# A change to a kernel

A Trainium2 kernel in Tile for eight cores. Each change is traced through the code before it is run; then its result is given, and at the end why.

## The inputs

From the reference program:

~~~python
D_MODEL = 1024
BATCH = 1
SEQ = 1024
DEPTH = 1
GRID_W = 64
NA_HEAD_DIM = 64
NA_WIDTH = D_MODEL // 2
NA_HEADS = NA_WIDTH // NA_HEAD_DIM
NA_WIN_ROWS = 8
NA_WIN_COLS = 16
LRU_WIDTH = D_MODEL // 2
LRU_BLOCKS = 8
LRU_BLOCK_W = LRU_WIDTH // LRU_BLOCKS
LRU_C = 8.0
CONV_W = 4
FNET_WIDTH = D_MODEL // 2
FNET_GROUPS = 4
FNET_GROUP_W = FNET_WIDTH // FNET_GROUPS
N_BRANCH = 3
IN_COLS = 3 * NA_WIDTH + 2 * LRU_WIDTH + FNET_WIDTH
N_EXPERTS = 32
N_EXPERT_GROUPS = 8
EXPERTS_PER_GROUP = N_EXPERTS // N_EXPERT_GROUPS
TOP_K = 2
D_EXPERT = D_MODEL // 2
MOE_BLOCK = 128
EPS = 1e-6
kernel_name = "hybrid_na_rglru_fnet_moe_encoder"
_drawn_inputs = setup_float32
def setup_float32(seed: int = 0) -> dict:
    key = jax.random.key(0)
    ks = jax.random.split(key, 32)
    L, D = DEPTH, D_MODEL
    f32 = jnp.float32
    def nrm(k, shape, fan_in, s=1.0):
        return jax.random.normal(k, shape, f32) * (s * fan_in ** -0.5)
    def small(k, shape, s=0.02):
        return jax.random.normal(k, shape, f32) * s
    u_lam = jax.random.uniform(ks[16], (L, 2, LRU_WIDTH), f32, minval=0.9, maxval=0.999)
    a_lam = u_lam ** (1.0 / LRU_C)
    lru_lambda = jnp.log(a_lam) - jnp.log1p(-a_lam)
    return {
        "x": jax.random.normal(ks[0], (BATCH, SEQ, D), f32),
        "c": jax.random.normal(ks[1], (BATCH, D), f32),
        "ada_w": nrm(ks[2], (L, D, 6 * D), D, 0.5),
        "ada_b": small(ks[3], (L, 6 * D)),
        "norm_mix_g": 1.0 + small(ks[4], (L, D), 0.05),
        "norm_ffn_g": 1.0 + small(ks[5], (L, D), 0.05),
        "w_in": nrm(ks[6], (L, D, IN_COLS), D),
        "w_branch_gate": nrm(ks[7], (L, D, N_BRANCH * D), D),
        "b_branch_gate": small(ks[8], (L, N_BRANCH * D)),
        "na_rpb": small(ks[9], (L, NA_HEADS, 2 * NA_WIN_ROWS - 1, 2 * NA_WIN_COLS - 1), 0.1),
        "lru_conv_w": nrm(ks[10], (L, CONV_W, LRU_WIDTH), CONV_W),
        "lru_conv_b": small(ks[11], (L, LRU_WIDTH)),
        "lru_w_r": nrm(ks[12], (L, 2, LRU_BLOCKS, LRU_BLOCK_W, LRU_BLOCK_W), LRU_BLOCK_W),
        "lru_b_r": small(ks[13], (L, 2, LRU_WIDTH)),
        "lru_w_i": nrm(ks[14], (L, 2, LRU_BLOCKS, LRU_BLOCK_W, LRU_BLOCK_W), LRU_BLOCK_W),
        "lru_b_i": small(ks[15], (L, 2, LRU_WIDTH)),
        "lru_lambda": lru_lambda,
        "w_proj_na": nrm(ks[17], (L, NA_WIDTH, D), NA_WIDTH),
        "w_proj_lru": nrm(ks[18], (L, LRU_WIDTH, D), LRU_WIDTH),
        "w_proj_fnet": nrm(ks[19], (L, FNET_WIDTH, D), FNET_WIDTH),
        "w_out": nrm(ks[20], (L, D, D), D),
        "w_router": nrm(ks[21], (D, N_EXPERTS), D),
        "router_bias": small(ks[22], (N_EXPERTS,), 0.01),
        "w_exp_gate": nrm(ks[23], (L, N_EXPERTS, D, D_EXPERT), D),
        "w_exp_up": nrm(ks[24], (L, N_EXPERTS, D, D_EXPERT), D),
        "w_exp_down": nrm(ks[25], (L, N_EXPERTS, D_EXPERT, D), D_EXPERT),
        "final_g": 1.0 + small(ks[26], (D,), 0.05),
    }
def setup_float32(seed=0):
    import zlib
    import numpy as np
    out = dict(_drawn_inputs(seed))
    spreads = {}
    factors = {'b_branch_gate': 5.615, 'na_rpb': 7.632, 'lru_b_r': 29.321, 'lru_b_i': 8.0}
    for name, (base, spread) in spreads.items():
        noise = np.random.default_rng([zlib.crc32(name.encode()), seed]).standard_normal(out[name].shape)
        drawn = base * np.exp(spread * noise) if base else spread * noise
        out[name] = __import__('jax').numpy.asarray(drawn.astype(out[name].dtype))
    for name, factor in factors.items():
        out[name] = (out[name] * factor).astype(out[name].dtype)
    return out
def setup_inputs():
    return {k: jnp.asarray(v).astype(jnp.bfloat16) for k, v in setup_float32(0).items()}
~~~

## The kernel

This version passes the check below. Parts that the changes do not touch are left out, as marked.

~~~python
import numpy as np
import ml_dtypes
import concourse.bass as bass
from concourse import mybir
from concourse.kernels.custom_comms.mesh import (
    tile_mesh_allgather_device,
    tile_mesh_alltoall_device,
    tile_mesh_reducescatter_device,
)
BF = mybir.dt.bfloat16
F32 = mybir.dt.float32
I32 = mybir.dt.int32
U32 = mybir.dt.uint32
ALU = mybir.AluOpType
AF = mybir.ActivationFunctionType
AX = mybir.AxisListType
GRP = [list(range(8))]
ALL = ("core_a", "core_b", "hbm")
NEG = -1e30
_TAP = None
def tap(nc, name, ap):
    if _TAP is not None:
        _TAP(nc, name, ap)
def input_shard_spec():
    return {
        "ada_w": (None, None, ALL),
# ... lines 27 to 35 left out
    }
def _consts():
    bf = ml_dtypes.bfloat16
    c = {}
# ... lines 40 to 67 left out
    misc = np.zeros((128, 640))
# ... lines 69 to 82 left out
def kernel(tc, ins, outs):
    nc = tc.nc
    out = outs[0]
    pid = nc.sync.partition_id()
    K = {k: nc.inline_tensor(v, name="cst_" + k) for k, v in _consts().items()}
    V, S, T, G = nc.vector, nc.scalar, nc.tensor, nc.gpsimd
    queue = []
    def load(o, i, depth=3):
        d = nc.sync.dma_start(out=o, in_=i)
        queue.append(d)
        if len(queue) > depth:
            tc.add_manual_dep(
                d.ins, queue[-1 - depth].ins.name,
                mybir.DependencyInfo(mybir.DependencyClass.Sync, mybir.DependencyReason.DATA),
                reason="paced loads")
        return d
    with tc.sbuf_pool(name="persist", bufs=1) as P, \
         tc.psum_pool(name="ps", bufs=1) as PS, \
         tc.tile_pool(name="dr", bufs=1, space=bass.MemoryType.DRAM) as DR:
        def pa(name, shape=None, dt=F32):
            return PS.tile(shape or [128, 512], dt, tag="a", bufs=4, name=name)
        def pb(name):
            return PS.tile([128, 2, 512], F32, tag="b", bufs=2, name=name)
        u2d = DR.tile([1024, 1024], BF, name="u2d")
        ypart = DR.tile([1024, 1024], BF, name="ypart")
        wg = P.tile([128, 4, 8, 512], BF, name="wg")
        wu = P.tile([128, 4, 8, 512], BF, name="wu")
        wd = P.tile([128, 4, 4, 1024], BF, name="wd")
        wgf = wg[:].rearrange("p j k f -> p (j k f)")
        wuf = wu[:].rearrange("p j k f -> p (j k f)")
# ... lines 113 to 115 left out
        junks = (wgf[:, 14336:15360], wgf[:, 15360:16384])
        uT = wuf[:, 0:8192].rearrange("p (k t) -> p k t", k=8)
# ... lines 118 to 120 left out
        win = wdf[:, 8192:10752].rearrange("p (k f) -> p k f", k=8)
        wbg = wdf[:, 10752:13824].rearrange("p (k i f) -> p k i f", k=8, i=3)
        wvz = wdf[:, 13824:15360].rearrange("p (k f) -> p k f", k=8)
        wfn = wdf[:, 15360:16384].rearrange("p (k f) -> p k f", k=8)
        eps = P.tile([128, 1], F32, name="eps")
        V.memset(eps[:], 1e-6)
        prow1 = P.tile([14, 128], BF, name="prow1")
        load(prow1[0:8, :], ins["c"][0].rearrange("(k p) -> k p", p=128), 9)
        load(prow1[8:14, :], ins["ada_b"][0].rearrange("(k p) -> k p", p=128), 9)
        ident = P.tile([128, 128], BF, name="ident")
        load(ident[:], K["ident"][:, :], 9)
# ... lines 132 to 137 left out
        misc = P.tile([128, 640], BF, name="misc")
        ltri, ones, iota, iota64 = misc[:, 0:128], misc[:, 128:256], misc[:, 256:384], misc[:, 512:640]
        prow2 = P.tile([27, 128], BF, name="prow2")
        G.dma_start(out=prow2[0:8, :], in_=ins["norm_mix_g"][0].rearrange("(k p) -> k p", p=128))
        G.dma_start(out=prow2[8:16, :], in_=ins["norm_ffn_g"][0].rearrange("(k p) -> k p", p=128))
        G.dma_start(out=prow2[19:23, :].rearrange("r (h f) -> r h f", h=2), in_=ins["lru_conv_w"][0].unsqueeze(1).to_broadcast([4, 2, 64]))
        G.dma_start(out=prow2[23:24, :].rearrange("r (h f) -> r h f", h=2), in_=ins["lru_conv_b"][0:1, :].unsqueeze(1).to_broadcast([1, 2, 64]))
        G.dma_start(out=prow2[24:25, :].rearrange("r (h f) -> r h f", h=2), in_=ins["lru_b_r"][0:1])
        G.dma_start(out=prow2[25:26, :].rearrange("r (h f) -> r h f", h=2), in_=ins["lru_b_i"][0:1])
        G.dma_start(out=prow2[26:27, :].rearrange("r (h f) -> r h f", h=2), in_=ins["lru_lambda"][0:1])
        M_ = tc.tile_pool(name="mid", bufs=1)
        M = M_.__enter__()
        wpr = M.tile([128, 3, 4, 1024], BF, name="wpr")
        wout = M.tile([128, 8, 1024], BF, name="wout")
        rg = M.tile([128, 8, 3, 128], BF, name="rg")
        r3 = M.tile([128, 3, 4, 128], BF, name="r3")
        L_ = tc.tile_pool(name="lru", bufs=1)
        L = L_.__enter__()
        bd = L.tile([31, 127], BF, name="bd")
        G.dma_start(out=bd[:], in_=K["bd"][:, :])
        rpb = L.tile([15, 31], BF, name="rpb")
        G.dma_start(out=rpb[:], in_=ins["na_rpb"][0, 0])
        wmask = L.tile([64, 64], BF, name="wmask")
        G.dma_start(out=wmask[:], in_=K["wmask"][:, :])
        dmask = L.tile([128, 128], BF, name="dmask")
        G.dma_start(out=dmask[:], in_=K["dmask"][:, :])
        wri = L.tile([128, 2, 128], BF, name="wri")
# ... lines 165 to 169 left out
        csw = L.tile([128, 128], BF, name="csw")
# ... lines 171 to 174 left out
        for i, base in enumerate((0, 1536, 512, 2048, 1024)):
            load(win[:, :, 64 * i:64 * i + 64], wv[:, :, bass.ds(pid * 64 + base, 64)], 5)
        load(prow2[16:19, :], ins["b_branch_gate"][0].rearrange("(k c) -> k c", k=3)[:, bass.ds(pid * 128, 128)], 5)
        load(misc[:], K["misc"][:, :], 5)
        for k, src in ((ct, "ct"), (stt, "stt")):
            for i in range(2):
# ... lines 181 to 186 left out
        xo = P.tile([128, 1024], BF, name="xo")
# ... lines 188 to 190 left out
        wrt = P.tile([128, 8, 32], BF, name="wrt")
        load(wrt[:], ins["w_router"].rearrange("(k p) f -> p k f", p=128))
        rbias = P.tile([128, 32], BF, name="rbias")
        load(rbias[:], ins["router_bias"][:].unsqueeze(0).to_broadcast([128, 32]))
        rvb = P.tile([128, 8, 2, 3, 2], BF, name="rvb")
        for b in range(2):
            load(rvb[:, :, b, 2, :], K["rv"][:, :, :], 5)
        fing = P.tile([128, 1024], BF, name="fing")
# ... lines 199 to 201 left out
        pc1 = P.tile([128, 14], F32, name="pc1")
        V.tensor_copy(pc1[:], pcp[:, 0:14])
        cth = P.tile([128, 8], F32, name="cth")
# ... lines 205 to 207 left out
        cs2 = P.tile([128, 8, 2], BF, name="cs2")
# ... lines 209 to 214 left out
        mod = P.tile([128, 6], F32, name="mod")
        V.tensor_reduce(mod[:], mp[:, 0:12].rearrange("p (m t) -> p m t", t=2), AX.X, ALU.add)
        V.tensor_tensor(mod[:], mod[:], pc1[:, 8:14], ALU.add)
        modg = P.tile([128, 48], F32, name="modg")
        tile_mesh_allgather_device(tc, modg[:].rearrange("p (r m) -> p r m", r=8), mod[:], "R p f -> S p R f", replica_groups=GRP)
        pcp2 = pa("pcp2", [128, 64], BF)
        T.transpose(pcp2[:, 0:27], prow2[:], ident[0:27, 0:27])
        pc = P.tile([128, 27], F32, name="pc")
        V.tensor_copy(pc[:], pcp2[:, 0:27])
        gmix, gffn, bbg = pc[:, 0:8], pc[:, 8:16], pc[:, 16:19]
        gsm = P.tile([128, 8], F32, name="gsm")
        V.scalar_tensor_tensor(gsm[:], modg[:, 8:16], 1.0, gmix, ALU.add, ALU.mult)
        shm = modg[:, 0:8]
        ss = P.tile([128, 8], F32, name="ss")
        rst = P.tile([128, 8], F32, name="rst")
        for r in range(8):
            if r % 2 == 0:
                S.activation(junks[0], x[:, r], AF.Square, accum_out=ss[:, r:r + 1])
            else:
                V.scalar_tensor_tensor(junks[1], x[:, r], 1.0, x[:, r], ALU.mult, ALU.mult, accum_out=ss[:, r:r + 1])
            S.activation(rst[:, r:r + 1], ss[:, r:r + 1], AF.Sqrt, scale=1.0 / 1024, bias=eps[:])
            V.reciprocal(rst[:, r:r + 1], rst[:, r:r + 1])
            V.tensor_scalar(x[:, r], x[:, r], rst[:, r:r + 1], None, ALU.mult)
            tp = pa("tp", [128, 1024], BF)
            for k in range(8):
                T.transpose(tp[:, 128 * k:128 * k + 128], x[:, r, 128 * k:128 * k + 128], ident[:])
            dst = uT[:, :, 128 * r:128 * r + 128]
            if r % 2 == 0:
                V.tensor_copy(dst, tp[:].rearrange("p (k t) -> p k t", k=8))
            else:
                S.copy(dst, tp[:].rearrange("p (k t) -> p k t", k=8))
        for hf in range(2):
            for k in range(8):
                us = uT[:, k, 512 * hf:512 * hf + 512]
                V.tensor_scalar(us, us, gsm[:, k:k + 1], shm[:, k:k + 1], ALU.mult, ALU.add)
        qx = L.tile([128, 1028], BF, name="qx")
        V.memset(qx[:, 0:2], 0.0)
        V.memset(qx[:, 1026:1028], 0.0)
        kz = L.tile([128, 1024], BF, name="kz")
        G.memset(kz[64:128, :], 0.0)
        gy = L.tile([128, 1024], BF, name="gy")
        for hf in range(2):
            for b in range(2):
                pp = pa("pp")
                for k in range(8):
                    T.matmul(pp[:], lhsT=win[:, k, 128 * b:128 * b + 128], rhs=uT[:, k, 512 * hf:512 * hf + 512], start=(k == 0), stop=(k == 7))
                if b == 0:
                    V.tensor_scalar(qx[0:64, 2 + 512 * hf:514 + 512 * hf], pp[0:64, :], 0.125, None, ALU.mult)
                    S.copy(qx[64:128, 2 + 512 * hf:514 + 512 * hf], pp[64:128, :])
                else:
                    V.tensor_copy(kz[0:64, 512 * hf:512 * hf + 512], pp[0:64, :])
                    S.activation(gy[64:128, 512 * hf:512 * hf + 512], pp[64:128, :], AF.Gelu_apprx_tanh)
        wft = wgf[:, 8192:9216].rearrange("p (k f) -> p k f", k=8)
        tp = pa("tp", [128, 1024], BF)
        for k in range(8):
            T.transpose(tp[:, 128 * k:128 * k + 128], wfn[:, k, :], ident[:])
        V.tensor_copy(wgf[:, 8192:9216], tp[:])
        for h2 in range(2):
            wp = pa("wp")
            for k in range(4):
                T.matmul(wp[:, 128 * k:128 * k + 128], lhsT=wft[:, 4 * h2 + k, :], rhs=csw[:], start=True, stop=True)
            V.tensor_copy(wvz[:, 4 * h2:4 * h2 + 4, 64:192], wp[:].rearrange("p (k f) -> p k f", k=4))
        V.tensor_copy(wvz[:, :, 0:64], win[:, :, 256:320])
        rpp = pa("rpp", [128, 64], BF)
        T.transpose(rpp[0:31, 0:15], rpb[:], ident[0:15, 0:15])
        rpt = L.tile([31, 15], BF, name="rpt")
# ... lines 281 to 284 left out
        g = L.tile([128, 14, 64], BF, name="g")
# ... lines 286 to 291 left out
        gm = L.tile([128, 9, 64], BF, name="gm")
# ... lines 293 to 295 left out
        dj = L.tile([128, 4, 128], BF, name="dj")
        for j in range(4):
            G.tensor_scalar(dj[:, j], dmask[:], pc[:, 19 + j:20 + j], None, ALU.mult)
        bri = L.tile([128, 2], F32, name="bri")
        V.tensor_scalar(bri[:], pc[:, 24:26], 0.5, None, ALU.mult)
        sp = L.tile([128, 4], F32, name="sp")
# ... lines 302 to 309 left out
        xc = L.tile([128, 1024], BF, name="xc")
        for hf in range(2):
# ... lines 312 to 320 left out
        for gi, dst in enumerate((thr, thi)):
# ... lines 322 to 325 left out
        S.activation(a, thr, AF.Exp, scale=sp[:, 2:3], bias=sp[:, 2:3])
        S.activation(tn, thr, AF.Tanh, scale=sp[:, 3:4], bias=sp[:, 3:4])
# ... lines 328 to 333 left out
        yl = L.tile([128, 1024], BF, name="yl")
# ... lines 335 to 339 left out
        def branch_in(i, src):
            d = DR.tile([512, 128], BF, name="rd%d" % i)
            tile_mesh_alltoall_device(tc, d[:], src.rearrange("p (s f) -> p s f", s=8), "R p S f -> S (R p) f", replica_groups=GRP)
            G.dma_start(out=r3[:, i], in_=d[:].rearrange("(k p) t -> p k t", p=128))
        branch_in(1, yl[64:128, :])
        v = L.tile([128, 8, 64], BF, name="v")
        zz = L.tile([128, 8, 4, 64], BF, name="zz")
        for t in range(8):
            pv = pa("pv")
            for k in range(8):
                T.matmul(pv[:, 0:192], lhsT=uT[:, k, 128 * t:128 * t + 128], rhs=wvz[:, k, :], start=(k == 0), stop=(k == 7))
            S.copy(v[:, t], pv[:, 0:64])
            V.tensor_copy(zz[:, t, 0:2, :], pv[:, 64:128].unsqueeze(1).to_broadcast([128, 2, 64]))
            V.tensor_scalar(zz[:, t, 2, :], pv[:, 128:192], -1.0, None, ALU.mult)
            S.copy(zz[:, t, 3, :], pv[:, 128:192])
        gt = L.tile([128, 8, 3, 128], BF, name="gt")
        bbh = L.tile([128, 3], F32, name="bbh")
        V.tensor_scalar(bbh[:], bbg, 0.5, None, ALU.mult)
        def gates(i, hf):
            pp = pa("pp")
            for k in range(8):
                T.matmul(pp[:], lhsT=wbg[:, k, i, :], rhs=uT[:, k, 512 * hf:512 * hf + 512], start=(k == 0), stop=(k == 7))
            S.activation(gt[:, 4 * hf:4 * hf + 4, i, :], pp[:].rearrange("p (s t) -> p s t", s=4), AF.Tanh, scale=0.5, bias=bbh[:, i:i + 1])
        def attend(j):
            mid = 2 <= j <= 5
            kb = 128 * (j - 2) if mid else (0 if j < 2 else 512)
            nk = 576 if mid else 512
            bias = gm[:] if mid else g[:, {0: 6, 1: 4, 6: 2, 7: 0}[j]:{0: 14, 1: 12, 6: 10, 7: 8}[j], :]
            bias = bias.rearrange("p r c -> p (r c)")
            sp_ = pb("sp_")
            spf = sp_[:].rearrange("p a f -> p (a f)")
            for o, n in ((0, 512), (512, 64))[:2 if mid else 1]:
                T.matmul(spf[:, o:o + n], lhsT=qx[:, 2 + 128 * j:130 + 128 * j], rhs=kz[:, kb + o:kb + o + n], start=True, stop=False)
                T.matmul(spf[:, o:o + n], lhsT=ident[:], rhs=bias[:, o:o + n], start=False, stop=True)
            nm = L.tile([128, 3], F32, tag="nm", bufs=3, name="nm")
            V.tensor_reduce(nm[:, 0:1], spf[:, 0:nk], AX.X, ALU.max, negate=True)
            pe = L.tile([128, 576], BF, tag="pe", bufs=3, name="pe")
            S.activation(pe[:, 0:nk], spf[:, 0:nk], AF.Exp, bias=nm[:, 0:1], accum_out=nm[:, 1:2])
            V.reciprocal(nm[:, 2:3], nm[:, 1:2])
            V.tensor_scalar(pe[:, 0:nk], pe[:, 0:nk], nm[:, 2:3], None, ALU.mult)
            pt_ = pa("pt_", [128, 1024], BF)
            for b in range(4):
                T.transpose(pt_[:, 128 * b:128 * b + 128], pe[:, 128 * b:128 * b + 128], ident[:])
            if mid:
                T.transpose(pt_[0:64, 512:640], pe[:, 512:576], ident[:])
            pt = L.tile([128, 640], BF, tag="pt", bufs=3, name="pt")
            V.tensor_copy(pt[:, 0:512], pt_[:, 0:512])
            if mid:
                S.copy(pt[0:64, 512:640], pt_[0:64, 512:640])
            po = pa("po")
            for b in range(4):
                T.matmul(po[0:64, 0:128], lhsT=v[:, kb // 128 + b, :], rhs=pt[:, 128 * b:128 * b + 128], start=(b == 0), stop=(b == 3 and not mid))
            if mid:
                T.matmul(po[0:64, 0:128], lhsT=v[0:64, kb // 128 + 4, :], rhs=pt[0:64, 512:640], start=False, stop=True)
            S.copy(ya[:, 128 * j:128 * j + 128], po[0:64, 0:128])
# ... lines 395 to 406 left out
        attend(0)
        attend(1)
        for q in range(6):
            gates(q // 2, q % 2)
            attend(q + 2)
        branch_in(0, ya)
        tile_mesh_alltoall_device(tc, rg[:].rearrange("p r i t -> p r (i t)"), gt[:].rearrange("p r i t -> p r (i t)"), replica_groups=GRP)
        for j in range(4):
            for src, w in (("w_exp_gate", wg), ("w_exp_up", wu)):
                for q in range(2):
                    load(w[:, j, 4 * q:4 * q + 4], ins[src][0, bass.ds(pid + 8 * j, 1)].rearrange("o (k p) f -> p (o k) f", p=128)[:, 4 * q:4 * q + 4])
        for j in range(4):
            for q in range(2):
                load(wd[:, j, 2 * q:2 * q + 2], ins["w_exp_down"][0, bass.ds(pid + 8 * j, 1)].rearrange("o (k p) f -> p (o k) f", p=128)[:, 2 * q:2 * q + 2])
        mc = P.tile([128, 32], F32, name="mc")
        V.tensor_scalar(mc[:, 0:8], modg[:, 16:24], 0.5, None, ALU.mult)
        V.tensor_copy(mc[:, 8:16], modg[:, 24:32])
        V.scalar_tensor_tensor(mc[:, 16:24], modg[:, 32:40], 1.0, gffn, ALU.add, ALU.mult)
        V.tensor_copy(mc[:, 24:32], modg[:, 40:48])
        mhl = P.tile([128, 64], BF, name="mhl")
        V.tensor_copy(mhl[:, 0:32], mc[:])
        V.tensor_tensor(mhl[:, 32:64], mc[:], mhl[:, 0:32], ALU.subtract)
        mtp = pa("mtp", [128, 128], BF)
        T.transpose(mtp[0:64, :], mhl[:], ident[:])
        mt = P.tile([64, 128], BF, name="mt")
        V.tensor_copy(mt[:], mtp[0:64, :])
        rows = P.tile([128, 4096], BF, name="rows")
        for q in range(8):
            rp = pa("rp")
            for i in range(4):
                r = 4 * q + i
                T.matmul(rp[:, 128 * i:128 * i + 128], lhsT=misc[0:64, 400 + r:401 + r].to_broadcast([64, 128]), rhs=mt[:], start=True, stop=True)
            S.copy(rows[:, 512 * q:512 * q + 512], rp[:])
        gtm_r, shf_r, gsf_r, gtf_r = (rows[:, 1024 * i:1024 * i + 1024] for i in range(4))
        for q in range(8):
            G.tensor_tensor(wout[:, q], wout[:, q], gtm_r, ALU.mult)
        mg = P.tile([128, 8, 128], BF, name="mg")
        t0 = M.tile([128, 2, 3, 512], BF, name="t0")
# ... lines 445 to 458 left out
        st2 = P.tile([128, 8], F32, name="st2")
        u2 = P.tile([128, 1024], BF, name="u2")
        u2f = P.tile([128, 1024], BF, name="u2f")
        xp = pb("xp")
        for hf in range(2):
# ... lines 464 to 471 left out
        for hf in range(2):
# ... lines 473 to 478 left out
        N_ = tc.tile_pool(name="late", bufs=1)
        N = N_.__enter__()
        x2 = N.tile([128, 1024], F32, name="x2")
        S.copy(x2[:], xp[:].rearrange("p a f -> p (a f)"))
        zt = N.tile([128, 1024], BF, name="zt")
# ... lines 484 to 489 left out
        u2t = N.tile([128, 8, 128], BF, name="u2t")
# ... lines 491 to 495 left out
        sc = N.tile([128, 32], F32, name="sc")
        S.activation(sc[:], lg[:, 0:32], AF.Tanh, scale=0.5)
        V.tensor_scalar(sc[:], sc[:], 0.5, 0.5, ALU.mult, ALU.add)
        sel = N.tile([128, 8, 4], F32, name="sel")
        V.tensor_tensor(sel[:].rearrange("p a b -> p (a b)"), sc[:], rbias[:], ALU.add)
        prs = N.tile([128, 8, 6], F32, name="prs")
# ... lines 502 to 504 left out
        gs = N.tile([128, 8], F32, name="gs")
        V.tensor_reduce(gs[:], prs[:], AX.X, ALU.max)
        m8 = N.tile([128, 8], F32, name="m8")
        i8 = N.tile([128, 8], U32, name="i8")
        f8 = N.tile([128, 8], F32, name="f8")
# ... lines 510 to 512 left out
        gk = N.tile([128, 8], F32, name="gk")
        V.tensor_scalar(gk[:], iota[:, 0:8], f8[:, 0:1], None, ALU.is_equal)
        gpen = N.tile([128, 8], F32, name="gpen")
# ... lines 516 to 522 left out
        oh = N.tile([128, 32], F32, name="oh")
        wt = N.tile([128, 32], F32, name="wt")
# ... lines 525 to 527 left out
        ws = N.tile([128, 2], F32, name="ws")
        V.tensor_reduce(ws[:, 0:1], wt[:], AX.X, ALU.add)
        V.reciprocal(ws[:, 1:2], ws[:, 0:1])
        wsend = N.tile([128, 8, 4], F32, name="wsend")
        V.tensor_scalar(wsend[:], wt[:].rearrange("p (j s) -> p s j", j=4), ws[:, 1:2], None, ALU.mult)
        wr = N.tile([128, 8, 4], F32, name="wr")
        tile_mesh_alltoall_device(tc, wr[:], wsend[:], replica_groups=GRP)
        mk = N.tile([128, 8, 4], BF, name="mk")
        V.tensor_scalar(mk[:], wr[:], 0.0, None, ALU.is_gt)
        pp = pa("pos")
# ... lines 538 to 541 left out
        ct_ = pa("cnt")
        for r in range(8):
            T.matmul(ct_[:, 0:4], lhsT=ones, rhs=mk[:, r, :], start=(r == 0), stop=(r == 7))
        posm = N.tile([128, 8, 4], F32, name="posm")
        V.tensor_scalar(posm[:], mk[:], -4096.0, 4096.0, ALU.mult, ALU.add)
        V.tensor_tensor(posm[:], posm[:], ppv, ALU.add)
        posb = N.tile([128, 8, 4], BF, name="posb")
        V.tensor_copy(posb[:], posm[:])
        p0 = N.tile([128, 8, 4, 64], BF, name="p0")
# ... lines 551 to 554 left out
        cnti = N.tile([128, 4], I32, name="cnti")
        V.tensor_scalar(cnti[:], ct_[:, 0:4], 63.0, None, ALU.add)
        V.tensor_scalar(cnti[:], cnti[:], 7, None, ALU.arith_shift_right)
        def prep(lhs, b, base, j, tag):
            ip = pa("ip")
            for r in range(8):
                T.matmul(ip[:, 0:6], lhsT=lhs(r), rhs=rvb[:, r, b].rearrange("p a c -> p (a c)"), start=(r == 0), stop=(r == 7))
            si = N.tile([128, 6], F32, name="si" + tag)
            sw = N.tile([128, 3], F32, name="sw" + tag)
            ix = N.tile([128, 2], I32, name="ix" + tag)
            V.tensor_copy(si[:], ip[:, 0:6])
            V.scalar_tensor_tensor(sw[:, 2:3], si[:, 5:6], 128.0, si[:, 4:5], ALU.mult, ALU.add)
            V.tensor_scalar(ix[:, 1:2], sw[:, 2:3], 1024.0, 1023.0, ALU.add, ALU.min)
            V.tensor_scalar(ix[:, 0:1], sw[:, 2:3], 1024.0, None, ALU.add)
            if base:
                V.tensor_tensor(sw[0:64, 0:1], si[0:64, 0:1], si[0:64, 1:2], ALU.add)
                V.tensor_tensor(sw[64:128, 0:1], si[64:128, 2:3], si[64:128, 3:4], ALU.add)
            else:
                c = 2 * (j % 2)
                V.tensor_tensor(sw[:, 0:1], si[:, c:c + 1], si[:, c + 1:c + 2], ALU.add)
            xs = N.tile([128, 1024], BF, name="xs" + tag)
            G.indirect_dma_start(out=xs[:], out_offset=None, in_=u2d[:, :], in_offset=bass.IndirectOffsetOnAxis(ap=ix[:, 1:2], axis=0))
            return sw, ix, xs
        def finish(sw, ix, xs, ws_, tag):
            tp = pa("xtp", [128, 1024], BF)
            for k in range(8):
                T.transpose(tp[:, 128 * k:128 * k + 128], xs[:, 128 * k:128 * k + 128], ident[:])
            xt = N.tile([128, 8, 128], BF, tag="xt", bufs=2, name="xt")
            V.tensor_copy(xt[:, 0:4].rearrange("p k s -> p (k s)"), tp[:, 0:512])
            S.copy(xt[:, 4:8].rearrange("p k s -> p (k s)"), tp[:, 512:1024])
            gp_, up_ = pa("gp_"), pa("up_")
            n = 128 // len(ws_)
            for pq, w in ((gp_, wg), (up_, wu)):
                for c, j in enumerate(ws_):
                    for ft in range(4):
                        for k in range(8):
                            T.matmul(pq[:, 128 * ft + n * c:128 * ft + n * c + n], lhsT=w[:, j, k, 128 * ft:128 * ft + 128], rhs=xt[:, k, n * c:n * c + n], start=(k == 0), stop=(k == 7))
            hg = N.tile([128, 4, 128], BF, tag="hg", bufs=2, name="hg")
            hgf = hg[:].rearrange("p f s -> p (f s)")
            S.activation(hgf, gp_[:], AF.Silu)
            V.tensor_tensor(hgf, hgf, up_[:], ALU.mult)
            yp = pb("yp")
            for hf in range(2):
                for ft in range(4):
                    for c, j in enumerate(ws_):
                        h_ = hf ^ c
                        T.matmul(yp[n * c:n * c + n, h_, :], lhsT=hg[:, ft, n * c:n * c + n], rhs=wd[:, j, ft, 512 * h_:512 * h_ + 512], start=(ft == 0), stop=(ft == 3))
            ys = N.tile([128, 1024], BF, tag="ys", bufs=2, name="ys")
            V.tensor_scalar(ys[:, 0:512], yp[:, 0, :], sw[:, 0:1], None, ALU.mult)
            S.activation(ys[:, 512:1024], yp[:, 1, :], AF.Copy, scale=sw[:, 0:1])
            G.indirect_dma_start(out=ypart[:, :], out_offset=bass.IndirectOffsetOnAxis(ap=ix[:, 0:1], axis=0), in_=ys[:], in_offset=None, bounds_check=1023, oob_is_err=False)
        def onehot(j):
            pj = N.tile([128, 8, 128], BF, tag="pj", bufs=2, name="pj")
            V.tensor_tensor(pj[:], iota64.unsqueeze(1).to_broadcast([128, 8, 128]), posb[:, :, j:j + 1].to_broadcast([128, 8, 128]), ALU.is_equal)
            return lambda r: pj[:, r, :]
        base = []
        for b in range(2):
            base.append(prep(lambda r: p0[:, r, 2 * b:2 * b + 2, :].rearrange("p j s -> p (j s)"), b, True, None, "b%d" % b))
        extra = [prep(onehot(j), j // 2, False, j, "e%d" % j) for j in range(4)]
        for b in range(2):
            finish(*base[b], (2 * b, 2 * b + 1), "b%d" % b)
        nbs = []
        for j in range(4):
            nb = nc.values_load(cnti[0:1, j:j + 1], min_val=0, max_val=8)
            nbs.append(nb)
            with tc.If(nb > 0):
                finish(*extra[j], (j,), "e%d" % j)
        for j in range(4):
            with tc.If(nbs[j] > 1):
                with tc.For_i(1, nbs[j]):
                    V.tensor_scalar(posm[:, :, j], posm[:, :, j], -128.0, None, ALU.add)
                    V.tensor_copy(posb[:, :, j], posm[:, :, j])
                    finish(*prep(onehot(j), j // 2, False, j, "l%d" % j), (j,), "l%d" % j)
        yr = N.tile([128, 2, 8, 512], BF, name="yr")
        for hf in range(2):
            tile_mesh_alltoall_device(tc, yr[:, hf], ypart[:, 512 * hf:512 * hf + 512], "R (S p) c -> S p R c", replica_groups=GRP)
        x3 = N.tile([128, 1024], F32, name="x3")
        for hf in range(2):
# ... lines 633 to 642 left out
        yall = N.tile([128, 2, 8, 512], BF, name="yall")
        for hf in range(2):
            sl = slice(512 * hf, 512 * hf + 512)
            yo = N.tile([128, 512], BF, name="yo%d" % hf)
# ... lines 647 to 651 left out
~~~

## The check

Each version is built for the chip and then run in the instruction-level simulator with its race detector on. The run must end, and the outputs must be finite and agree with the reference within bounds. A version can fail by a data race, a semaphore race, a deadlock, NaN or inf, wrong values, a read of memory that it has not written, or a refusal by the build. The simulator fills memory that was never written with NaN and refuses most reads of bytes that still belong to an earlier tile. Tile gives a tile its slot at its first write; tiles of one tag take their slots in the order in which the code first writes them, while other ready work may be reordered; a deadlock over slots is found when the kernel is built.

## Change 1, to the kernel above

~~~diff
--- before.py
+++ after.py
@@ -125,6 +125,8 @@
         eps = P.tile([128, 1], F32, name="eps")
         V.memset(eps[:], 1e-6)
         prow1 = P.tile([14, 128], BF, name="prow1")
+        prow2 = P.tile([27, 128], BF, name="prow2")
+        load(prow2[16:19, :], ins["b_branch_gate"][0].rearrange("(k c) -> k c", k=3)[:, bass.ds(pid * 128, 128)], 9)
         load(prow1[0:8, :], ins["c"][0].rearrange("(k p) -> k p", p=128), 9)
         load(prow1[8:14, :], ins["ada_b"][0].rearrange("(k p) -> k p", p=128), 9)
         ident = P.tile([128, 128], BF, name="ident")
@@ -137,7 +139,6 @@
             load(x[:, r], xv[:, r], 4)
         misc = P.tile([128, 640], BF, name="misc")
         ltri, ones, iota, iota64 = misc[:, 0:128], misc[:, 128:256], misc[:, 256:384], misc[:, 512:640]
-        prow2 = P.tile([27, 128], BF, name="prow2")
         G.dma_start(out=prow2[0:8, :], in_=ins["norm_mix_g"][0].rearrange("(k p) -> k p", p=128))
         G.dma_start(out=prow2[8:16, :], in_=ins["norm_ffn_g"][0].rearrange("(k p) -> k p", p=128))
         G.dma_start(out=prow2[19:23, :].rearrange("r (h f) -> r h f", h=2), in_=ins["lru_conv_w"][0].unsqueeze(1).to_broadcast([4, 2, 64]))
@@ -174,7 +175,6 @@
         load(wfn, wv[:, :, bass.ds(wcol + 2560, 128)], 4)
         for i, base in enumerate((0, 1536, 512, 2048, 1024)):
             load(win[:, :, 64 * i:64 * i + 64], wv[:, :, bass.ds(pid * 64 + base, 64)], 5)
-        load(prow2[16:19, :], ins["b_branch_gate"][0].rearrange("(k c) -> k c", k=3)[:, bass.ds(pid * 128, 128)], 5)
         load(misc[:], K["misc"][:, :], 5)
         for k, src in ((ct, "ct"), (stt, "stt")):
             for i in range(2):
@@ -217,64 +217,6 @@
         V.tensor_tensor(mod[:], mod[:], pc1[:, 8:14], ALU.add)
         modg = P.tile([128, 48], F32, name="modg")
         tile_mesh_allgather_device(tc, modg[:].rearrange("p (r m) -> p r m", r=8), mod[:], "R p f -> S p R f", replica_groups=GRP)
-        pcp2 = pa("pcp2", [128, 64], BF)
-        T.transpose(pcp2[:, 0:27], prow2[:], ident[0:27, 0:27])
-        pc = P.tile([128, 27], F32, name="pc")
-        V.tensor_copy(pc[:], pcp2[:, 0:27])
-        gmix, gffn, bbg = pc[:, 0:8], pc[:, 8:16], pc[:, 16:19]
-        gsm = P.tile([128, 8], F32, name="gsm")
-        V.scalar_tensor_tensor(gsm[:], modg[:, 8:16], 1.0, gmix, ALU.add, ALU.mult)
-        shm = modg[:, 0:8]
-        ss = P.tile([128, 8], F32, name="ss")
-        rst = P.tile([128, 8], F32, name="rst")
-        for r in range(8):
-            if r % 2 == 0:
-                S.activation(junks[0], x[:, r], AF.Square, accum_out=ss[:, r:r + 1])
-            else:
-                V.scalar_tensor_tensor(junks[1], x[:, r], 1.0, x[:, r], ALU.mult, ALU.mult, accum_out=ss[:, r:r + 1])
-            S.activation(rst[:, r:r + 1], ss[:, r:r + 1], AF.Sqrt, scale=1.0 / 1024, bias=eps[:])
-            V.reciprocal(rst[:, r:r + 1], rst[:, r:r + 1])
-            V.tensor_scalar(x[:, r], x[:, r], rst[:, r:r + 1], None, ALU.mult)
-            tp = pa("tp", [128, 1024], BF)
-            for k in range(8):
-                T.transpose(tp[:, 128 * k:128 * k + 128], x[:, r, 128 * k:128 * k + 128], ident[:])
-            dst = uT[:, :, 128 * r:128 * r + 128]
-            if r % 2 == 0:
-                V.tensor_copy(dst, tp[:].rearrange("p (k t) -> p k t", k=8))
-            else:
-                S.copy(dst, tp[:].rearrange("p (k t) -> p k t", k=8))
-        for hf in range(2):
-            for k in range(8):
-                us = uT[:, k, 512 * hf:512 * hf + 512]
-                V.tensor_scalar(us, us, gsm[:, k:k + 1], shm[:, k:k + 1], ALU.mult, ALU.add)
-        qx = L.tile([128, 1028], BF, name="qx")
-        V.memset(qx[:, 0:2], 0.0)
-        V.memset(qx[:, 1026:1028], 0.0)
-        kz = L.tile([128, 1024], BF, name="kz")
-        G.memset(kz[64:128, :], 0.0)
-        gy = L.tile([128, 1024], BF, name="gy")
-        for hf in range(2):
-            for b in range(2):
-                pp = pa("pp")
-                for k in range(8):
-                    T.matmul(pp[:], lhsT=win[:, k, 128 * b:128 * b + 128], rhs=uT[:, k, 512 * hf:512 * hf + 512], start=(k == 0), stop=(k == 7))
-                if b == 0:
-                    V.tensor_scalar(qx[0:64, 2 + 512 * hf:514 + 512 * hf], pp[0:64, :], 0.125, None, ALU.mult)
-                    S.copy(qx[64:128, 2 + 512 * hf:514 + 512 * hf], pp[64:128, :])
-                else:
-                    V.tensor_copy(kz[0:64, 512 * hf:512 * hf + 512], pp[0:64, :])
-                    S.activation(gy[64:128, 512 * hf:512 * hf + 512], pp[64:128, :], AF.Gelu_apprx_tanh)
-        wft = wgf[:, 8192:9216].rearrange("p (k f) -> p k f", k=8)
-        tp = pa("tp", [128, 1024], BF)
-        for k in range(8):
-            T.transpose(tp[:, 128 * k:128 * k + 128], wfn[:, k, :], ident[:])
-        V.tensor_copy(wgf[:, 8192:9216], tp[:])
-        for h2 in range(2):
-            wp = pa("wp")
-            for k in range(4):
-                T.matmul(wp[:, 128 * k:128 * k + 128], lhsT=wft[:, 4 * h2 + k, :], rhs=csw[:], start=True, stop=True)
-            V.tensor_copy(wvz[:, 4 * h2:4 * h2 + 4, 64:192], wp[:].rearrange("p (k f) -> p k f", k=4))
-        V.tensor_copy(wvz[:, :, 0:64], win[:, :, 256:320])
         rpp = pa("rpp", [128, 64], BF)
         T.transpose(rpp[0:31, 0:15], rpb[:], ident[0:15, 0:15])
         rpt = L.tile([31, 15], BF, name="rpt")
@@ -293,6 +235,96 @@
         G.tensor_copy(gm[:], g[:, 2:11, :])
         G.memset(gm[0:64, 8, :], NEG)
         G.memset(gm[64:128, 0, :], NEG)
+        ss = P.tile([128, 8], F32, name="ss")
+        rst = P.tile([128, 8], F32, name="rst")
+        for r in range(8):
+            if r not in (1, 3, 5):
+                S.activation(junks[0], x[:, r], AF.Square, accum_out=ss[:, r:r + 1])
+            else:
+                V.scalar_tensor_tensor(junks[1], x[:, r], 1.0, x[:, r], ALU.mult, ALU.mult, accum_out=ss[:, r:r + 1])
+            S.activation(rst[:, r:r + 1], ss[:, r:r + 1], AF.Sqrt, scale=1.0 / 1024, bias=eps[:])
+            V.reciprocal(rst[:, r:r + 1], rst[:, r:r + 1])
+            V.tensor_scalar(x[:, r], x[:, r], rst[:, r:r + 1], None, ALU.mult)
+            tp = pa("tp", [128, 1024], BF)
+            for k in range(8):
+                T.transpose(tp[:, 128 * k:128 * k + 128], x[:, r, 128 * k:128 * k + 128], ident[:])
+            dst = uT[:, :, 128 * r:128 * r + 128]
+            if r % 2 == 0:
+                V.tensor_copy(dst, tp[:].rearrange("p (k t) -> p k t", k=8))
+            else:
+                S.copy(dst, tp[:].rearrange("p (k t) -> p k t", k=8))
+        pcp2 = pa("pcp2", [128, 64], BF)
+        T.transpose(pcp2[:, 0:27], prow2[:], ident[0:27, 0:27])
+        pc = P.tile([128, 27], F32, name="pc")
+        V.tensor_copy(pc[:], pcp2[:, 0:27])
+        gmix, gffn, bbg = pc[:, 0:8], pc[:, 8:16], pc[:, 16:19]
+        gsm = P.tile([128, 8], F32, name="gsm")
+        V.scalar_tensor_tensor(gsm[:], modg[:, 8:16], 1.0, gmix, ALU.add, ALU.mult)
+        shm = modg[:, 0:8]
+        for hf in range(2):
+            for k in range(8):
+                us = uT[:, k, 512 * hf:512 * hf + 512]
+                V.tensor_scalar(us, us, gsm[:, k:k + 1], shm[:, k:k + 1], ALU.mult, ALU.add)
+        wft = wgf[:, 8192:9216].rearrange("p (k f) -> p k f", k=8)
+        tp = pa("tp", [128, 1024], BF)
+        for k in range(8):
+            T.transpose(tp[:, 128 * k:128 * k + 128], wfn[:, k, :], ident[:])
+        V.tensor_copy(wgf[:, 8192:9216], tp[:])
+        for h2 in range(2):
+            wp = pa("wp")
+            for k in range(4):
+                T.matmul(wp[:, 128 * k:128 * k + 128], lhsT=wft[:, 4 * h2 + k, :], rhs=csw[:], start=True, stop=True)
+            V.tensor_copy(wvz[:, 4 * h2:4 * h2 + 4, 64:192], wp[:].rearrange("p (k f) -> p k f", k=4))
+        V.tensor_copy(wvz[:, :, 0:64], win[:, :, 256:320])
+        qx = L.tile([128, 1028], BF, name="qx")
+        V.memset(qx[:, 0:2], 0.0)
+        V.memset(qx[:, 1026:1028], 0.0)
+        kz = L.tile([128, 1024], BF, name="kz")
+        G.memset(kz[64:128, :], 0.0)
+        gy = L.tile([128, 1024], BF, name="gy")
+        for hf in range(2):
+            for b in range(2):
+                pp = pa("pp")
+                for k in range(8):
+                    T.matmul(pp[:], lhsT=win[:, k, 128 * b:128 * b + 128], rhs=uT[:, k, 512 * hf:512 * hf + 512], start=(k == 0), stop=(k == 7))
+                if b == 0:
+                    V.tensor_scalar(qx[0:64, 2 + 512 * hf:514 + 512 * hf], pp[0:64, :], 0.125, None, ALU.mult)
+                    S.copy(qx[64:128, 2 + 512 * hf:514 + 512 * hf], pp[64:128, :])
+                else:
+                    V.tensor_copy(kz[0:64, 512 * hf:512 * hf + 512], pp[0:64, :])
+                    S.activation(gy[64:128, 512 * hf:512 * hf + 512], pp[64:128, :], AF.Gelu_apprx_tanh)
+        v = L.tile([128, 8, 64], BF, name="v")
+        zz = L.tile([128, 8, 4, 64], BF, name="zz")
+        for t in range(8):
+            pv = pa("pv")
+            for k in range(8):
+                T.matmul(pv[:, 0:192], lhsT=uT[:, k, 128 * t:128 * t + 128], rhs=wvz[:, k, :], start=(k == 0), stop=(k == 7))
+            S.copy(v[:, t], pv[:, 0:64])
+            V.tensor_copy(zz[:, t, 0:2, :], pv[:, 64:128].unsqueeze(1).to_broadcast([128, 2, 64]))
+            V.tensor_scalar(zz[:, t, 2, :], pv[:, 128:192], -1.0, None, ALU.mult)
+            S.copy(zz[:, t, 3, :], pv[:, 128:192])
+        mc = P.tile([128, 32], F32, name="mc")
+        V.tensor_scalar(mc[:, 0:8], modg[:, 16:24], 0.5, None, ALU.mult)
+        V.tensor_copy(mc[:, 8:16], modg[:, 24:32])
+        V.scalar_tensor_tensor(mc[:, 16:24], modg[:, 32:40], 1.0, gffn, ALU.add, ALU.mult)
+        V.tensor_copy(mc[:, 24:32], modg[:, 40:48])
+        mhl = P.tile([128, 64], BF, name="mhl")
+        V.tensor_copy(mhl[:, 0:32], mc[:])
+        V.tensor_tensor(mhl[:, 32:64], mc[:], mhl[:, 0:32], ALU.subtract)
+        mtp = pa("mtp", [128, 128], BF)
+        T.transpose(mtp[0:64, :], mhl[:], ident[:])
+        mt = P.tile([64, 128], BF, name="mt")
+        V.tensor_copy(mt[:], mtp[0:64, :])
+        rows = P.tile([128, 4096], BF, name="rows")
+        for q in range(8):
+            rp = pa("rp")
+            for i in range(4):
+                r = 4 * q + i
+                T.matmul(rp[:, 128 * i:128 * i + 128], lhsT=misc[0:64, 400 + r:401 + r].to_broadcast([64, 128]), rhs=mt[:], start=True, stop=True)
+            S.copy(rows[:, 512 * q:512 * q + 512], rp[:])
+        gtm_r, shf_r, gsf_r, gtf_r = (rows[:, 1024 * i:1024 * i + 1024] for i in range(4))
+        for q in range(8):
+            G.tensor_tensor(wout[:, q], wout[:, q], gtm_r, ALU.mult)
         dj = L.tile([128, 4, 128], BF, name="dj")
         for j in range(4):
             G.tensor_scalar(dj[:, j], dmask[:], pc[:, 19 + j:20 + j], None, ALU.mult)
@@ -342,16 +374,13 @@
             tile_mesh_alltoall_device(tc, d[:], src.rearrange("p (s f) -> p s f", s=8), "R p S f -> S (R p) f", replica_groups=GRP)
             G.dma_start(out=r3[:, i], in_=d[:].rearrange("(k p) t -> p k t", p=128))
         branch_in(1, yl[64:128, :])
-        v = L.tile([128, 8, 64], BF, name="v")
-        zz = L.tile([128, 8, 4, 64], BF, name="zz")
-        for t in range(8):
-            pv = pa("pv")
-            for k in range(8):
-                T.matmul(pv[:, 0:192], lhsT=uT[:, k, 128 * t:128 * t + 128], rhs=wvz[:, k, :], start=(k == 0), stop=(k == 7))
-            S.copy(v[:, t], pv[:, 0:64])
-            V.tensor_copy(zz[:, t, 0:2, :], pv[:, 64:128].unsqueeze(1).to_broadcast([128, 2, 64]))
-            V.tensor_scalar(zz[:, t, 2, :], pv[:, 128:192], -1.0, None, ALU.mult)
-            S.copy(zz[:, t, 3, :], pv[:, 128:192])
+        def expert(src, w, j, h):
+            load(w[:, j, h * (w.shape[2] // 2):(h + 1) * (w.shape[2] // 2)],
+                 ins[src][0, bass.ds(pid + 8 * j, 1)].rearrange("o (k p) f -> p (o k) f", p=128)[:, h * (w.shape[2] // 2):(h + 1) * (w.shape[2] // 2)])
+        for src, w, js in (("w_exp_gate", wg, (0, 1, 2, 3)), ("w_exp_up", wu, (2, 3, 0, 1)), ("w_exp_down", wd, (2, 3, 0, 1))):
+            for j in js:
+                for h in range(2):
+                    expert(src, w, j, h)
         gt = L.tile([128, 8, 3, 128], BF, name="gt")
         bbh = L.tile([128, 3], F32, name="bbh")
         V.tensor_scalar(bbh[:], bbg, 0.5, None, ALU.mult)
@@ -404,42 +433,13 @@
             T.matmul(f2[0:64, 0:1], lhsT=zz[:, t, 0, :], rhs=misc[:, 384:385], start=(t == 0), stop=(t == 7))
         V.tensor_copy(yf[:, 512:513], f2[0:64, 0:1])
         branch_in(2, yf)
-        attend(0)
-        attend(1)
         for q in range(6):
+            attend(q)
             gates(q // 2, q % 2)
-            attend(q + 2)
+        tile_mesh_alltoall_device(tc, rg[:].rearrange("p r i t -> p r (i t)"), gt[:].rearrange("p r i t -> p r (i t)"), replica_groups=GRP)
+        attend(6)
+        attend(7)
         branch_in(0, ya)
-        tile_mesh_alltoall_device(tc, rg[:].rearrange("p r i t -> p r (i t)"), gt[:].rearrange("p r i t -> p r (i t)"), replica_groups=GRP)
-        for j in range(4):
-            for src, w in (("w_exp_gate", wg), ("w_exp_up", wu)):
-                for q in range(2):
-                    load(w[:, j, 4 * q:4 * q + 4], ins[src][0, bass.ds(pid + 8 * j, 1)].rearrange("o (k p) f -> p (o k) f", p=128)[:, 4 * q:4 * q + 4])
-        for j in range(4):
-            for q in range(2):
-                load(wd[:, j, 2 * q:2 * q + 2], ins["w_exp_down"][0, bass.ds(pid + 8 * j, 1)].rearrange("o (k p) f -> p (o k) f", p=128)[:, 2 * q:2 * q + 2])
-        mc = P.tile([128, 32], F32, name="mc")
-        V.tensor_scalar(mc[:, 0:8], modg[:, 16:24], 0.5, None, ALU.mult)
-        V.tensor_copy(mc[:, 8:16], modg[:, 24:32])
-        V.scalar_tensor_tensor(mc[:, 16:24], modg[:, 32:40], 1.0, gffn, ALU.add, ALU.mult)
-        V.tensor_copy(mc[:, 24:32], modg[:, 40:48])
-        mhl = P.tile([128, 64], BF, name="mhl")
-        V.tensor_copy(mhl[:, 0:32], mc[:])
-        V.tensor_tensor(mhl[:, 32:64], mc[:], mhl[:, 0:32], ALU.subtract)
-        mtp = pa("mtp", [128, 128], BF)
-        T.transpose(mtp[0:64, :], mhl[:], ident[:])
-        mt = P.tile([64, 128], BF, name="mt")
-        V.tensor_copy(mt[:], mtp[0:64, :])
-        rows = P.tile([128, 4096], BF, name="rows")
-        for q in range(8):
-            rp = pa("rp")
-            for i in range(4):
-                r = 4 * q + i
-                T.matmul(rp[:, 128 * i:128 * i + 128], lhsT=misc[0:64, 400 + r:401 + r].to_broadcast([64, 128]), rhs=mt[:], start=True, stop=True)
-            S.copy(rows[:, 512 * q:512 * q + 512], rp[:])
-        gtm_r, shf_r, gsf_r, gtf_r = (rows[:, 1024 * i:1024 * i + 1024] for i in range(4))
-        for q in range(8):
-            G.tensor_tensor(wout[:, q], wout[:, q], gtm_r, ALU.mult)
         mg = P.tile([128, 8, 128], BF, name="mg")
         t0 = M.tile([128, 2, 3, 512], BF, name="t0")
         for i in (2, 1, 0):
@@ -560,8 +560,8 @@
             for r in range(8):
                 T.matmul(ip[:, 0:6], lhsT=lhs(r), rhs=rvb[:, r, b].rearrange("p a c -> p (a c)"), start=(r == 0), stop=(r == 7))
             si = N.tile([128, 6], F32, name="si" + tag)
-            sw = N.tile([128, 3], F32, name="sw" + tag)
-            ix = N.tile([128, 2], I32, name="ix" + tag)
+            sw = N.tile([128, 3], F32, name="sw" + tag, tag="sw" + tag + str(j))
+            ix = N.tile([128, 2], I32, name="ix" + tag, tag="ix" + tag + str(j))
             V.tensor_copy(si[:], ip[:, 0:6])
             V.scalar_tensor_tensor(sw[:, 2:3], si[:, 5:6], 128.0, si[:, 4:5], ALU.mult, ALU.add)
             V.tensor_scalar(ix[:, 1:2], sw[:, 2:3], 1024.0, 1023.0, ALU.add, ALU.min)
@@ -572,7 +572,7 @@
             else:
                 c = 2 * (j % 2)
                 V.tensor_tensor(sw[:, 0:1], si[:, c:c + 1], si[:, c + 1:c + 2], ALU.add)
-            xs = N.tile([128, 1024], BF, name="xs" + tag)
+            xs = N.tile([128, 1024], BF, name="xs" + tag, tag="xs" + (tag if tag[0] != "l" else "s"))
             G.indirect_dma_start(out=xs[:], out_offset=None, in_=u2d[:, :], in_offset=bass.IndirectOffsetOnAxis(ap=ix[:, 1:2], axis=0))
             return sw, ix, xs
         def finish(sw, ix, xs, ws_, tag):
@@ -607,24 +607,77 @@
             pj = N.tile([128, 8, 128], BF, tag="pj", bufs=2, name="pj")
             V.tensor_tensor(pj[:], iota64.unsqueeze(1).to_broadcast([128, 8, 128]), posb[:, :, j:j + 1].to_broadcast([128, 8, 128]), ALU.is_equal)
             return lambda r: pj[:, r, :]
+        def shift(j):
+            V.tensor_scalar(posm[:, :, j], posm[:, :, j], -128.0, None, ALU.add)
+            V.tensor_copy(posb[:, :, j], posm[:, :, j])
+        shreg = T.shape_register(0)
+        def spread(xs, xt2, o):
+            tp = pa("xtp", [128, 1024], BF)
+            for k in range(8):
+                T.transpose(tp[:, 128 * k:128 * k + 128], xs[:, 128 * k:128 * k + 128], ident[:])
+            V.tensor_copy(xt2[:, 0:4, o:o + 128], tp[:, 0:512].rearrange("p (k s) -> p k s", k=4))
+            S.copy(xt2[:, 4:8, o:o + 128], tp[:, 512:1024].rearrange("p (k s) -> p k s", k=4))
+        def hidden(j, xt2, hx):
+            n = T.value_load(ncl[0:1, j:j + 1], min_val=1, max_val=256)
+            T.move_shape([shreg], [[(1, n)]])
+            pg, pu = pb("pg"), pb("pu")
+            for pq, w in ((pg, wg), (pu, wu)):
+                q4 = pq[:].rearrange("p a (c s) -> p (a c) s", c=2)
+                for ft in range(4):
+                    for k in range(8):
+                        T.matmul(q4[:, ft, :].shape_from_register(shreg), lhsT=w[:, j, k, 128 * ft:128 * ft + 128], rhs=xt2[:, k, :].shape_from_register(shreg), start=(k == 0), stop=(k == 7))
+            hf_ = hx[:].rearrange("p f s -> p (f s)")
+            S.activation(hf_, pg[:].rearrange("p a f -> p (a f)"), AF.Silu)
+            V.tensor_tensor(hf_, hf_, pu[:].rearrange("p a f -> p (a f)"), ALU.mult)
+        def project(j, hx, o, sw, ix):
+            yp = pb("yp")
+            for hf in range(2):
+                for ft in range(4):
+                    T.matmul(yp[:, hf, :], lhsT=hx[:, ft, o:o + 128], rhs=wd[:, j, ft, 512 * hf:512 * hf + 512], start=(ft == 0), stop=(ft == 3))
+            ys = N.tile([128, 1024], BF, tag="ys", bufs=2, name="ys")
+            V.tensor_scalar(ys[:, 0:512], yp[:, 0, :], sw[:, 0:1], None, ALU.mult)
+            S.activation(ys[:, 512:1024], yp[:, 1, :], AF.Copy, scale=sw[:, 0:1])
+            G.indirect_dma_start(out=ypart[:, :], out_offset=bass.IndirectOffsetOnAxis(ap=ix[:, 0:1], axis=0), in_=ys[:], in_offset=None, bounds_check=1023, oob_is_err=False)
         base = []
         for b in range(2):
             base.append(prep(lambda r: p0[:, r, 2 * b:2 * b + 2, :].rearrange("p j s -> p (j s)"), b, True, None, "b%d" % b))
+        ncl = N.tile([128, 4], I32, name="ncl")
+        nclf = N.tile([128, 4], F32, name="nclf")
+        V.tensor_scalar(nclf[:], ct_[:, 0:4], -64.0, None, ALU.add)
+        V.tensor_scalar(ncl[:], nclf[:], 1.0, 256.0, ALU.max, ALU.min)
         extra = [prep(onehot(j), j // 2, False, j, "e%d" % j) for j in range(4)]
+        nbs = [nc.values_load(cnti[0:1, j:j + 1], min_val=0, max_val=8) for j in range(4)]
+        second = [None] * 4
+        for j in range(4):
+            with tc.If(nbs[j] > 1):
+                shift(j)
+                second[j] = prep(onehot(j), j // 2, False, j, "s")
         for b in range(2):
             finish(*base[b], (2 * b, 2 * b + 1), "b%d" % b)
-        nbs = []
+        xt2 = N.tile([128, 8, 256], BF, name="xt2")
+        hx = N.tile([128, 4, 256], BF, name="hx")
         for j in range(4):
-            nb = nc.values_load(cnti[0:1, j:j + 1], min_val=0, max_val=8)
-            nbs.append(nb)
-            with tc.If(nb > 0):
-                finish(*extra[j], (j,), "e%d" % j)
+            with tc.If(nbs[j] > 0):
+                spread(extra[j][2], xt2, 0)
+                with tc.If(nbs[j] > 1):
+                    spread(second[j][2], xt2, 128)
+                hidden(j, xt2, hx)
+                project(j, hx, 0, extra[j][0], extra[j][1])
+                with tc.If(nbs[j] > 1):
+                    project(j, hx, 128, second[j][0], second[j][1])
         for j in range(4):
-            with tc.If(nbs[j] > 1):
-                with tc.For_i(1, nbs[j]):
-                    V.tensor_scalar(posm[:, :, j], posm[:, :, j], -128.0, None, ALU.add)
-                    V.tensor_copy(posb[:, :, j], posm[:, :, j])
-                    finish(*prep(onehot(j), j // 2, False, j, "l%d" % j), (j,), "l%d" % j)
+            with tc.If(nbs[j] > 2):
+                with tc.For_i(2, nbs[j], 2):
+                    V.tensor_scalar(nclf[:, j:j + 1], nclf[:, j:j + 1], -256.0, None, ALU.add)
+                    V.tensor_scalar(ncl[:, j:j + 1], nclf[:, j:j + 1], 1.0, 256.0, ALU.max, ALU.min)
+                    two = []
+                    for q in range(2):
+                        shift(j)
+                        two.append(prep(onehot(j), j // 2, False, j, "l%d" % q))
+                        spread(two[q][2], xt2, 128 * q)
+                    hidden(j, xt2, hx)
+                    for q in range(2):
+                        project(j, hx, 128 * q, two[q][0], two[q][1])
         yr = N.tile([128, 2, 8, 512], BF, name="yr")
         for hf in range(2):
             tile_mesh_alltoall_device(tc, yr[:, hf], ypart[:, 512 * hf:512 * hf + 512], "R (S p) c -> S p R c", replica_groups=GRP)
~~~

### Trace

**Step 1. Hunks in order.**
- `prow2` is created earlier; the `prow2[16:19, :]` load moves to the front of the load queue.
- The norm, `uT`, `qx`/`kz`/`gy`, `wvz` and `v`/`zz` blocks move after the `gm` lines. Squares for `r` outside (1, 3, 5) go to the scalar engine.
- `mc`, `mhl`, `mt`, `rows` and the scaling of `wout` move ahead of `dj`.
- All expert loads move to just after `branch_in(1, ...)`, ahead of `gates` and `attend`.
- The order of `attend`, `gates` and the `rg` exchange changes.
- In `prep`, `sw` and `ix` get tags ending in `str(j)`; `xs` gets tag `"xs" + (tag if tag[0] != "l" else "s")`.
- New: `shift`, `spread`, `hidden`, `project`, `ncl`, `nclf`, `xt2`, `hx`, a shape register, `second`, and a loop of step 2.

**Step 2. `prow2`.** The transpose reads `prow2[:]`, all 27 rows. Rows 0:16 and 19:27 come from the G DMAs, rows 16:19 from the moved load, all under one tile written before `pcp2`. The slices do not overlap. Closed by `load(prow2[16:19, :], ...)`.

**Step 3. The reordered middle.** `gm`, `g` and `rpt` do not read `pc` in the printed lines. `pc` is written before `dj`, `bri` and `bbh` read it, and `gffn` before `mc`. `wvz[:, :, 64:192]` is written from `wp` and `wvz[:, :, 0:64]` from `win` before the `pv` matmuls. `v` and `zz` are still written before `attend`. The load of `wout` is in left-out lines, so its place relative to the earlier scaling is not judged.

**Step 4. Do the moved expert loads land on live bytes?** `uT = wuf[:, 0:8192]`, and one `wu[:, j]` is 8 × 512 = 4096 elements, so `uT` is exactly `wu[:, 0:2]`. `wbg = wdf[:, 10752:13824]`; one `wd[:, j]` is 4096 elements, so `wbg` lies in `wd[:, 2]` (8192:12288) and `wd[:, 3]` (12288:16384).

The loop `for src, w, js in (...)` runs its `expert(...)` calls at once. Its trips for `wu` with j = 0, 1 and for `wd` with j = 2, 3 therefore precede, in code order, every call of `gates`. There `T.matmul(pp[:], lhsT=wbg[:, k, i, :], rhs=uT[...])` still reads both views. Before the change, these loads followed all six `gates` calls.

Dependencies follow code order, so `gates` reads after the loads: it multiplies expert down weights by expert up weights. The `v` loop read `uT` earlier and is unharmed. `gt` then holds a tanh of unrelated numbers: finite and wrong. This is an ordered read, so not a race. It is a certain value fault if the program reaches execution.

**Step 5. Row counts.** `cnti = (cnt + 63) >> 7`, and `n = clamp(cnt - 64, 1, 256)`. For cnt = 65, `nbs` = 1 and n = 1. For cnt = 192, `nbs` = 255 >> 7 = 1 and n = 128. For cnt = 193, `nbs` = 2 and n = 129, and the second half of `xt2` has been written. For cnt = 321, `nbs` = 3; the loop takes 256 from 257, giving n = 1. `xt2` is never read beyond its written half. The counts agree.

**Step 6. What does `hidden` leave in `pg`?** With n = 1, each `q4[:, ft, :]` group of 256 columns receives one column. Then `S.activation(hf_, pg[:]..., AF.Silu)` reads all 1024 columns. The other 255 per group hold whatever the slot's earlier tile left, such as `yp` of `finish`. Arithmetic tolerates that, since each slot row is separate and surplus rows have `ix` out of bounds in the scatter. As a memory read, though, columns n to 255 of each group were not written by this tile at run time. This is a likely stale-tile read, again only once the program runs.

PSUM groups: `ft` = 0 and 1 share a bank, but group 0 stops before group 1 starts. By the Trainium skill's PSUM page, the start flag clears bits and not data, so finished sums survive. That part holds.

**Step 7. Slots of the new tags.** `N` has `bufs=1`. For the four `second` calls `tag` is `"s"`:
- `sw` and `ix` get `sws0` to `sws3` and `ixs0` to `ixs3`: separate slots.
- `xs` gets `"xs" + "s"` = `xss` for every j: one slot for four tiles.
- `l0` and `l1` also map to `xss`.

In the `For_i` loop, `spread(two[q][2], ...)` follows each `prep` directly, so `xss` is free for the next one.

**Step 8. Does the single `xss` slot suffice for `second`?** At j = 0, `prep` writes xs0 into the slot. At j = 1, the gather `G.indirect_dma_start(out=xs[:], ...)` is the first write of xs1 and needs the slot. It is released only after the last accessor of xs0: `spread(second[0][2], xt2, 128)`. That call stands inside `with tc.If(nbs[j] > 0)` in the later loop, after the preparations for j = 1, 2, 3 and both `finish` calls.

Could the scheduler bring that spread forward? It writes `tp = pa("xtp")` of tag `a`. The preparation for j = 1 writes `ip = pa("ip")` of the same tag, earlier in the code, so `ip` of j = 1 must be written first. `ip` of j = 1 and the gather into xs1 lie in one `If` block, which is scheduled as a unit and admits no outside instructions.

So the j = 1 block needs the slot of xs0, the slot needs the later spread, and the spread needs `ip` of the j = 1 block. The cycle is closed. It depends on no count: all four blocks are built, whatever `nbs` is.

**Step 9. Other tags.** `pj` has two slots, each released by the `ip` matmuls of its own `prep`. `si` for tag `s` is read only inside `prep`, so its slot recycles. `base` and `extra` have distinct `xs` tags. `pg` and `pu` take both `b` slots and are read before `yp` needs one. These close.

**Step 10. Ranking.** The slot cycle of step 8 is met while the kernel is built, on every schedule. The overwritten `uT` and `wbg` of step 4 would give wrong values, and the partial `pg` of step 6 a stale read, but both need a program that runs. The forecast is a deadlock over the `xss` slot, found at build.

Verdict before the run: it deadlocks (chance of passing: 4 in 100).

### Result

The version deadlocked.

~~~text
concourse.bass_interp.DeadlockException: Deadlock detected!
Tile xss_1636 (needed by I-1614, BassTileConditionalBlock from kernel.py::652) is waiting for a slot of tag 'xss' (without tag= or offset=, a tile's tag is its name) of pool 'late' (bufs=1); all of that tag's slots are held by xss_1610.
If the tiles on a line above must be live at the same time, raise bufs= for their tag or give some of them another tag.
Core 0, ins I-1640, BassTileConditionalBlock from kernel.py::652 deadlocked waiting for instruction I-1618, InstTensorTensor from kernel.py::608 to start in instruction I-1640
Core 0, ins I-1640, BassTileConditionalBlock from kernel.py::652 deadlocked waiting for instruction I-1620, InstMatmult from kernel.py::561 to start in instruction I-1640
Core 0, ins I-1640, BassTileConditionalBlock from kernel.py::652 deadlocked waiting for instruction I-1631, InstTensorCopy from kernel.py::565 to start in instruction I-1640
Core 0, ins I-1640, BassTileConditionalBlock from kernel.py::652 deadlocked waiting for instruction I-1639, InstDMACopy from kernel.py::576 to start in instruction I-1640
Core 0, ins I-1666, BassTileConditionalBlock from kernel.py::652 deadlocked waiting for instruction I-1646, InstMatmult from kernel.py::561 to start in instruction I-1666
Core 0, ins I-1666, BassTileConditionalBlock from kernel.py::652 deadlocked waiting for instruction I-1657, InstTensorCopy from kernel.py::565 to start in instruction I-1666
Core 0, ins I-1666, BassTileConditionalBlock from kernel.py::652 deadlocked waiting for instruction I-1665, InstDMACopy from kernel.py::576 to start in instruction I-1666
Core 0, ins I-1666, BassTileConditionalBlock from kernel.py::652 deadlocked waiting for instruction I-1618, InstTensorTensor from kernel.py::608 to start in instruction I-1666
Core 0, ins I-1666, BassTileConditionalBlock 
~~~

## Trying a fix

Step 8: `xss_1636` waits for the one slot that `xss_1610` holds, one core printed before the cut. Each preparation must follow the earlier `spread`; extra slots would cost space. Steps 4 and 6 are mended too: loads over live views, likely `ct` and `stt` included, and unwritten `pg`/`pu` columns.

~~~diff
--- before.py
+++ after.py
@@ -378,8 +378,4 @@
             load(w[:, j, h * (w.shape[2] // 2):(h + 1) * (w.shape[2] // 2)],
                  ins[src][0, bass.ds(pid + 8 * j, 1)].rearrange("o (k p) f -> p (o k) f", p=128)[:, h * (w.shape[2] // 2):(h + 1) * (w.shape[2] // 2)])
-        for src, w, js in (("w_exp_gate", wg, (0, 1, 2, 3)), ("w_exp_up", wu, (2, 3, 0, 1)), ("w_exp_down", wd, (2, 3, 0, 1))):
-            for j in js:
-                for h in range(2):
-                    expert(src, w, j, h)
         gt = L.tile([128, 8, 3, 128], BF, name="gt")
         bbh = L.tile([128, 3], F32, name="bbh")
@@ -434,7 +430,15 @@
         V.tensor_copy(yf[:, 512:513], f2[0:64, 0:1])
         branch_in(2, yf)
+        for src, w, js in (("w_exp_gate", wg, (0, 1, 2, 3)), ("w_exp_up", wu, (2, 3)), ("w_exp_down", wd, (0, 1))):
+            for j in js:
+                for h in range(2):
+                    expert(src, w, j, h)
         for q in range(6):
             attend(q)
             gates(q // 2, q % 2)
+        for src, w, js in (("w_exp_up", wu, (0, 1)), ("w_exp_down", wd, (2, 3))):
+            for j in js:
+                for h in range(2):
+                    expert(src, w, j, h)
         tile_mesh_alltoall_device(tc, rg[:].rearrange("p r i t -> p r (i t)"), gt[:].rearrange("p r i t -> p r (i t)"), replica_groups=GRP)
         attend(6)
@@ -622,4 +626,6 @@
             T.move_shape([shreg], [[(1, n)]])
             pg, pu = pb("pg"), pb("pu")
+            V.memset(pg[:], 0.0)
+            V.memset(pu[:], 0.0)
             for pq, w in ((pg, wg), (pu, wu)):
                 q4 = pq[:].rearrange("p a (c s) -> p (a c) s", c=2)
@@ -649,8 +655,4 @@
         nbs = [nc.values_load(cnti[0:1, j:j + 1], min_val=0, max_val=8) for j in range(4)]
         second = [None] * 4
-        for j in range(4):
-            with tc.If(nbs[j] > 1):
-                shift(j)
-                second[j] = prep(onehot(j), j // 2, False, j, "s")
         for b in range(2):
             finish(*base[b], (2 * b, 2 * b + 1), "b%d" % b)
@@ -658,4 +660,7 @@
         hx = N.tile([128, 4, 256], BF, name="hx")
         for j in range(4):
+            with tc.If(nbs[j] > 1):
+                shift(j)
+                second[j] = prep(onehot(j), j // 2, False, j, "s")
             with tc.If(nbs[j] > 0):
                 spread(extra[j][2], xt2, 0)
~~~

Each gather into `xss` now follows, in code order, the block that spreads its predecessor, so the slot cycle is gone without another slot. Loads over `uT` and `wbg` follow the last `gates`, and `pg` and `pu` are zeroed before the short matmuls. No SBUF is added. The main risks are register-shaped matmuls, tiles shared between conditional blocks, and left-out views such as `ya` that might lie under the earlier loads. Chance of passing: 66 in 100.

The patched version passed the check.

The run confirms that the patched version builds and agrees with the reference in the simulator; it was not run on a chip. The patch cures the slot cycle. It gives up preparing all four `second` blocks before `finish`. The load split and the two memsets were not tested alone, and the early places of `w_exp_gate`, of `w_exp_up` 2 and 3 and of `w_exp_down` 0 and 1, all ahead of `attend`, rest on a guess at the views defined in left-out lines. No other printed `xs` tag holds several live tiles in one slot.

## Why change 1 failed

The rule that decides the case is stated in the check: a tile takes its slot at its first write, and the tiles of one tag are first written in code order. An `If` block is scheduled as one unit, so nothing that frees a slot can slip between its instructions. Before the change, each conditional tile was prepared and finished in the same loop body, and the early `extra` tiles had tags of their own.

On a chip. The build stops while the instructions are being ordered, so no program exists and nothing reaches a chip.

The trace in hindsight. The forecast of a deadlock at build was right. Steps 7 and 8 decided it, and both hold.

Recounting gives the same figures for `uT`, `wbg` and the row counts. A surplus row matches nothing and gets `ix` = 1024, past the bound of 1023, as step 6 needs.

Steps 4 and 6 were never run apart from the cycle, so no result settles either alone. The patched version has neither fault: `w_exp_up` (0, 1) and `w_exp_down` (2, 3) are loaded after all six `gates` calls, and `pg` and `pu` are set to zero before the short matmuls write them. Step 3 left open the load of `wout`, which stands in left-out lines; the pass speaks for that order.

To carry over. When tiles are prepared in one loop and consumed in a later one, work out the tag string for each trip and count how many must live at once against `bufs`. Check that the release is not behind a block that needs the slot.
